# A change to a kernel

A Trainium2 kernel in raw Bass. Each change is traced through the code before it is run; then its result is given, and at the end why.

## The inputs

From the reference program:

~~~python
D_MODEL = 1024
BATCH = 1
SEQ = 256
DEPTH = 2
CTX_LEN = 256
GRID_W = 64
EPS = 1e-6
ADA_CHUNKS = 9
D_FF = 2816
FFN_RESIDUAL_WEIGHT = 0.5
D_MIX = D_MODEL
MLA_HEADS = 8
NOPE_DIM = 64
ROPE_DIM = 32
AXIS_DIM = ROPE_DIM // 2
QK_HEAD_DIM = NOPE_DIM + ROPE_DIM
V_HEAD_DIM = 64
Q_LORA = 384
KV_LORA = 256
ATT_WIDTH = MLA_HEADS * V_HEAD_DIM
ROPE_BASE = 10000.0
Q_BLOCK = 128
SG_GROUPS = 4
SG_GROUP_DIM = 64
SG_WIDTH = SG_GROUPS * SG_GROUP_DIM
CHUNK = 128
CONV_WIDTH = 256
CONV_K = 3
OFF_KV = Q_LORA
OFF_KPE = OFF_KV + KV_LORA
OFF_SG = OFF_KPE + ROPE_DIM
OFF_CONV = OFF_SG + 2 * SG_WIDTH
MIX_IN_DIM = OFF_CONV + 3 * CONV_WIDTH
HEAD_DIM = 64
D_MIX_2 = D_MODEL
D_MLSTM = D_MIX_2 // 2
D_NA = D_MIX_2 - D_MLSTM
H_MLSTM = D_MLSTM // HEAD_DIM
H_NA = D_NA // HEAD_DIM
N_GATE = 4 * H_MLSTM
D_IN = 4 * D_MLSTM + 3 * D_NA + N_GATE
MLSTM_CHUNK = 64
NA_ROWS_MAX = 8
NA_COLS = 16
D_FF_2 = 4 * D_MODEL
N_MOD = 6
F_BIAS_LO = 3.0
F_BIAS_HI = 6.0
_drawn_inputs = setup_inputs
def setup_inputs(seed=0):
    out = dict(first_inputs(seed))
    for name, value in second_inputs(seed + 1).items():
        if name != "x":
            out[name + "_2"] = value
    return out
def setup_inputs(seed=0):
    import zlib
    import numpy as np
    out = dict(_drawn_inputs(seed))
    spreads = {}
    factors = {'g_ffn1': 8.0,
     'g_mix': 5.236,
     'g_q_lat': 8.0,
     'g_kv_lat': 6.754,
     'g_q_head': 8.0,
     'g_k_head': 8.0,
     'g_sgu': 55.233,
     'b_spatial': 50.897,
     'g_out': 5.562,
     'g_ffn2': 8.0,
     'norm1_g_2': 6.916,
     'mlstm_norm_g_2': 64.0,
     'rpb_2': 50.088,
     'norm2_g_2': 4.84,
     'final_g_2': 8.116}
    for name, (base, spread) in spreads.items():
        noise = np.random.default_rng([zlib.crc32(name.encode()), seed]).standard_normal(out[name].shape)
        drawn = base * np.exp(spread * noise) if base else spread * noise
        out[name] = jnp.asarray(drawn.astype(out[name].dtype))
    for name, factor in factors.items():
        out[name] = (out[name] * factor).astype(out[name].dtype)
    return out
~~~

## The kernel

This version passes the check below. Parts that the changes do not touch are left out, as marked.

~~~python
from collections import namedtuple
from contextlib import ExitStack
import numpy as np
import concourse.bass as bass
from concourse import mybir
P = 128
D = 1024
DC = D // P
LAT, CTX = 256, 256
TOK = LAT + CTX
HALVES = ((0, LAT, 0), (LAT, TOK, 1))
EPS = 1e-6
GRID_W = 64
D_FF = 2816
PAIRS = D_FF // P
Q_LORA, KV_LORA, ROPE = 384, 256, 32
NOPE, QK, VD = 64, 96, 64
HEADS = 8
# ... lines 19 to 22 left out
ADA_AT = tuple(sum(ADA[:l]) for l in range(4))
D_MLP = 4 * D
MC = D_MLP // P
HD = 64
# ... lines 27 to 30 left out
NEG = -1.0e30
# ... lines 32 to 40 left out
DOWN_PLACE = {"P1": (0, 0), "P6": (0, 1), "P5": (1, 0), "P4": (1, 1), "P2": (2, 0), "P3": (2, 1)}
BANK_ENDS = ("P6", "P7", "P4", "P2")
PLACE = {"P1": (0, 0), "P2": (0, 1), "P3": (1, 0), "P7": (1, 1), "P5": (2, 0), "P6": (2, 1)}
# ... lines 44 to 48 left out
IDLE_BANK = 3
FED_BESIDE = {("ffn1", 0): (5, 2), ("ffn2", 0): (5, 2), ("ffn1", 1): (5, 2), ("mlp", 2): (3, 4)}
FED_RING = 4
SHORT_SETS = 4
U_SWIGLU, U_DOWN = 2 * PAIRS, PAIRS
MIX_FM = QC + KC + 1 + 6 + 2
FM_BEFORE = QC + KC + 1
AT_GATE, AT_SGU, AT_KEYS, AT_QUERIES, AT_CV = FM_BEFORE, (FM_BEFORE + 2, FM_BEFORE + 4), FM_BEFORE + 3, FM_BEFORE + 5, FM_BEFORE + 8
CV_ORDER = ((1, 0), (2, 0), (1, 1), (2, 1), (0, 0), (0, 1))
CV_BEFORE, CV_HEADS = 1, 5
CV_BESIDE = len(CV_ORDER) - CV_BEFORE
AT_VALUES = AT_CV + CV_BEFORE
U_MIX = AT_VALUES + 1
UPS = tuple([("key", c) for c in range(4)] + [("rope", r) for r in range(2)] + [("nope", c) for c in range(4)])
# ... lines 63 to 68 left out
EARLY_ROWS, LATE_ROWS = (0, 1, 2, 4, 5, 6), (3, 7)
EARLY_TILES, NEXT_TILES, LAST_TILES = (6, 7), (2, 3, 4), (0, 5, 1)
# ... lines 71 to 79 left out
def param_columns():
    at, off = {}, 0
    def put(key, width):
        nonlocal off
        at[key] = (off, width)
# ... lines 85 to 93 left out
    put("b_ada", sum(ADA) * DC)
    put("cond", DC * 4)
    return at, off
COLS, N_COLS = param_columns()
CONSTS = {}
_off = 0
for _name, _w in (("ident", P), ("ones", P), ("ada_sel", 8), ("row_sel", 63),
                  ("rot1", P), ("cos1", LAT), ("sin1", LAT),
                  ("pick_nope", 64), ("pick_rope", 64), ("pick_pe", 32), ("key_rows", 64),
                  ("rot2", P), ("cos2", LAT), ("sin2", LAT)):
    CONSTS[_name] = (_off, _w)
# ... lines 105 to 111 stand in the diff
Phase = namedtuple("Phase", ("kind", "at", "layer", "what", "tokens", "tiles", "blocks", "chunks", "pieces",
                             "shifted", "which", "n", "src", "glu_end", "ada"), defaults=(None,) * 12 + (0,))
class NormSpec:
    pass
def make_plan():
    count = dict.fromkeys(COUNTED, 0)
    count["glu"] = 2
    count["evac"] = 4
    count["ada"] = count["turn"] = 1
    plan = []
    def phase(kind, **more):
        adds = more.pop("adds")
        ph = Phase(kind=kind, at=Counts(**count), **more)
        for key, n in adds.items():
            count[key] += n
        plan.append(ph)
        return ph
# ... lines 129 to 137 stand in the diff
        norm(which, DC, tokens, tokens // LAT, True, layer)
        phase("up7", layer=layer, which=which, tokens=tokens, ada=ada, n=PAIRS,
              adds=dict(unit=U_SWIGLU, fed=ada, silu=PAIRS, glu=PAIRS, ada=ada, turn=min(ada, 1), prep=PAIRS, comb=4, fold=PAIRS,
                        folding=PAIRS))
        phase("down7", layer=layer, which=which, tokens=tokens, n=PAIRS, src="hidden", glu_end=count["glu"], ada=beside_down,
              adds=dict(unit=U_DOWN, h=2 * DC, prep=PAIRS, dfold=4, step=PAIRS - 2))
    phase("ada", blocks=2, adds=dict(unit=DC, ada=2, turn=2))
    for l in range(2):
        tokens = TOK if l == 0 else LAT
# ... lines 147 to 149 left out
        norm("mix", DC, TOK, 2, True, l)
        phase("mix_in", layer=l, tokens=tokens, tiles=tiles,
              adds=dict(unit=U_MIX, acc=MIX_FM + tiles, evac=MIX_FM + tiles, up=len(UPS)))
        norm("q_lat", QC, tokens, 1, False, l)
        norm("kv_lat", KC, TOK, 1, False, l)
        phase("values", layer=l, tokens=tokens, adds=dict(values=4))
        phase("gating", layer=l, tokens=tokens, tiles=tiles, adds=dict(sg=1))
        norm("sg", 2, tokens, 1, False, l)
        norm("cv", 2, tokens, 1, False, l)
        phase("heads", layer=l, tokens=tokens, tiles=tiles,
              adds=dict(unit=CV_BESIDE, head=HEADS, headtile=HEADS * tiles))
        norm("attn", 4, tokens, 1, False, l)
        phase("mix1", layer=l, which="mix", tokens=tokens, n=U_OUT, adds=dict(unit=U_OUT, out=4, h=DC * halves))
        swiglu(l, "ffn2", tokens)
    for l in range(2, 4):
        tokens = TOK if l == 2 else LAT
        halves, tiles = tokens // LAT, tokens // P
        norm("norm1", DC, TOK, 2, True, l)
        phase("gates", layer=l, adds=dict(unit=1 + 2 * 4, gates=1))
        phase("pairs", layer=l, tokens=tokens, tiles=tiles, adds=dict(pair=HP, pairtile=2 * HP * tiles))
        phase("mix2", layer=l, which="mix2", tokens=tokens, n=U_OUT, adds=dict(unit=U_OUT, out=4, h=DC * halves))
        norm("norm2", DC, tokens, tokens // LAT, True, l)
        ada, beside_down = FED_BESIDE.get(("mlp", l), (0, 0))
        phase("up7", layer=l, which="mlp", tokens=tokens, n=MC // 2, ada=ada,
              adds=dict(unit=MC, ada=ada, turn=min(ada, 1), fed=ada, glu=MC // 2, prep=MC // 2, comb=4, fold=MC // 2))
        phase("down7", layer=l, which="mlp", tokens=tokens, n=MC, src="hidden", glu_end=count["glu"],
              ada=beside_down, adds=dict(unit=MC, h=2 * DC, prep=MC, dfold=4, step=MC - 2))
    norm("final", DC, LAT, 1, False, 4)
    return plan, count
PLAN, TOTAL = make_plan()
FED_MLP = next(ph.at.ada - 1 for ph in PLAN if ph.kind == "up7" and ph.which == "mlp")
LATENT_ONLY = {ADA_AT[1] + v for v in range(5, ADA[1])} | {ADA_AT[3] + v for v in range(2, ADA[3])}
FED = [ph.at.ada - 1 + b for ph in PLAN if ph.kind in ("up7", "norm") for b in range(ph.ada)]
def build(nc, stream, scale_w, fed_w, pair_m, pair_n, na_bias, sg_w, masks, consts, params, xT, ctxT, ctx2T, outT):
    units = TOTAL["unit"]
    with ExitStack() as ctx:
        def sb(name, shape):
            return ctx.enter_context(nc.sbuf_tensor(name, shape, F32))
        def sem(name):
            return ctx.enter_context(nc.semaphore(name))
# ... lines 190 to 196 left out
        mod = sb("mod", [P, sum(ADA) * DC * 4])
        gain = sb("gain", [P, 16])
        gate = sb("gate", [P, 16])
        eps = sb("eps", [P, 1])
        root_table = sb("root_table", [1, 1])
        sa = sb("sa", [P, 2, TOK])
        std = sb("std", [P, P])
        rstd = sb("rstd", [P, 3, P])
# ... lines 205 to 244 left out
        PS = ctx.enter_context(nc.psum_tensor("PS", [P, 8, 512], F32))
        qlat, kvlat = arena[:, 0:3, :], arena[:, 3:5, :]
        cv = arena[:, 5:11, :]
# ... lines 248 to 251 left out
        sq = arena[:, 24:32, :]
# ... lines 253 to 297 left out
        ident, ones = const("ident"), const("ones")
# ... lines 299 to 311 left out
        ada_done = sem("ada_done")
        fed_in = [sem(f"fed_in{r}") for r in range(FED_RING)]
        fed_used = sem("fed_used")
        acc_ready = sem("acc_ready")
        acc_evacuated = sem("acc_evacuated")
        silu_done = sem("silu_done")
        glu_done = sem("glu_done")
        out_ready = sem("out_ready")
        h_ready = sem("h_ready")
        norm_sq = sem("norm_sq")
# ... lines 322 to 327 stand in the diff
        norm_shifted = sem("norm_shifted")
        dve_chain = sem("dve_chain")
        act_chain = sem("act_chain")
        sg_var = sem("sg_var")
        sg_std = sem("sg_std")
        sg_v = sem("sg_v")
        sg_mixed = sem("sg_mixed")
        sg_done = sem("sg_done")
        cv_done = sem("cv_done")
# ... lines 337 to 422 left out
        def normed(eng, ph):
            end = PLAN[PLAN.index(ph) + 1].at
            eng.wait_ge(norm_out, end.nout)
            if end.nshift > ph.at.nshift:
                eng.wait_ge(norm_shifted, end.nshift)
        def halves_of(ph):
            half = ph.tokens // 2
            return (0, half, 0), (half, ph.tokens, ph.tokens // LAT - 1)
        def norm_spec(ph):
            l = ph.layer
            s = NormSpec()
            s.dim = ph.chunks * P
            s.pieces = halves_of(ph) if ph.pieces == 2 else ((0, ph.tokens, 0),)
            s.group = 2 * ph.pieces
            if ph.shifted:
                s.src = h
                s.dst = xn
                s.bank = norm_bank(ph)
                k = {"ffn1": 0, "mix": 1, "ffn2": 2, "norm1": 0, "norm2": 1}[ph.what]
                s.scale = mod_of(l, 3 * k + 1)
                s.blocks = ADA_AT[l] + 3 * k + 2
                s.g = col({"ffn1": "g_ffn1", "mix": "g_mix", "ffn2": "g_ffn2", "norm1": "norm1_g",
                           "norm2": "norm2_g"}[ph.what], l, 0, DC)
                s.gain = lambda c, cnd: gain[:, 2 * c + cnd:2 * c + cnd + 1]
                s.shift = lambda c, cnd: mod_of(l, 3 * k)[:, c, cnd:cnd + 1]
            elif ph.what == "final":
                s.src, s.dst, s.bank = h, xn, norm_bank(ph)
                s.gain = lambda c, cnd: col("final_g", None, c)
            else:
                src, name, j, s.bank = {"q_lat": (qlat, "g_q_lat", 0, 4), "kv_lat": (kvlat, "g_kv_lat", 0, 5),
                                        "attn": (merged[:, 0:4, :], "g_out", 0, ATTN_BANK),
                                        "sg": (merged[:, 4:6, :], "g_out", 4, 4),
                                        "cv": (merged[:, 6:8, :], "g_out", 6, 0)}[ph.what]
                s.src = s.dst = src
                s.gain = lambda c, cnd: col(name, l, j + c)
            return s
        def beside(ph):
            i = PLAN.index(ph)
            return PLAN[i + 1:i + 8]
        def made_beside(ph):
            return ph.kind in ("values", "gating") or ph.kind == "norm" and ph.what in ("q_lat", "kv_lat", "sg", "cv")
        def squares(ph):
            if ph.what == "final" or ph.what == "norm1" and ph.layer == 3:
                return mix[:, 1280:5376].rearrange("p (c n) -> p c n", n=TOK)
            at = {"q_lat": 25, "kv_lat": 28, "sg": 21, "cv": 23, "attn": 0}.get(ph.what, 24)
            return arena[:, at:at + ph.chunks, :]
        def norm_bank(ph):
            before = [q for q in PLAN[:PLAN.index(ph)] if q.kind in ("down7", "mix1", "mix2")]
# ... lines 471 to 476 stand in the diff
            block, part = divmod(j - 2, 4)
            return block if part == 3 and 0 <= block < ph.ada else None
        def fed_bank_row(bank, block):
            return PS[:, bank, :].rearrange("p (c j h r) -> p h c j r", c=4, j=2, h=2)[:, :, :, :, block]
        def fed_slices(n):
            return fed_ring2 if FED[n] >= FED_MLP else fed_ring
        def fed_sums_of(n):
            if FED[n] < FED_MLP:
                return fed_sums[n % 2]
# ... lines 486 to 497 left out
        def down_at(ph, j, product):
            return 4 * (ph.at.dfold + j) + BANK_ENDS.index(product) + 1
        def down_region(ph, b, product):
            if product == "P7":
                return PS[:, 6 + b, 0:ph.tokens // 2]
            bank, half = 3 * b + DOWN_PLACE[product][0], DOWN_PLACE[product][1]
            return PS[:, bank, half * HALF:half * HALF + ph.tokens // 2]
        def chunk_order(ph):
            if ph.shifted or ph.what == "final":
                if ph.at.h and last_down(ph).kind == "down7":
                    return (1, 0, 3, 2, 5, 4, 7, 6)
            return tuple(range(ph.chunks))
        def region(ph, b, product):
            if product == "P4":
                bank, half = 6, b
            else:
                bank, half = 3 * b + PLACE[product][0], PLACE[product][1]
            return PS[:, bank, half * HALF:half * HALF + ph.tokens // 2]
        def halved(ph, row):
            return [row[:, a:b] for a, b, cnd in halves_of(ph)]
        def hidden_halves(ph, c):
            return halved(ph, hidden[:, c, :])
        def sums_of(ph, j):
            if ph.kind == "down7":
                return [*halved(ph, fold1[:, j % 2, :]), *halved(ph, fold2[:, j % 2, :])]
            if ph.which == "mlp":
                return [*hidden_halves(ph, 2 * j), *hidden_halves(ph, 2 * j + 1)]
            return [*halved(ph, sa[:, j % 2, :]), *hidden_halves(ph, j)]
# ... lines 526 to 531 left out
        def in_a_row(ph):
            i = PLAN.index(ph)
            if i + 1 < len(PLAN) and PLAN[i + 1].kind == "norm":
                return []
            first = i
            while PLAN[first - 1].kind == "norm":
                first -= 1
            return PLAN[first:i + 1]
# ... lines 540 to 545 left out
        def spot_of(x, per):
            return next(s for s in range(2 * per + 1) if x < 3 * DC * (s + 1) // (2 * per + 1))
        def neighbour_share(spot, per):
            return sum(SHARES[per][:spot])
        def neighbour_spot(x, per):
            return next(n for n in range(per) if x < neighbour_share(2 * n + 2, per))
# ... lines 552 to 562 left out
        def last_down(ph):
            return [q for q in PLAN[:PLAN.index(ph)] if q.kind in ("down7", "mix1", "mix2")][-1]
# ... lines 565 to 567 left out
        def _(sp):
            for at, src in ((0, xT), (LAT, ctxT)):
                sp.dma_start(h[:, :, at:at + LAT], src.rearrange("(c p) t -> p c t", p=P)).then_inc(x_in, 16)
# ... lines 571 to 583 left out
            for c in range(DC):
                sp.wait_ge(norm_scaled, TOTAL["scaled"] - DC + c + 1)
# ... lines 586 to 588 left out
        def _(pool):
            for ph in PLAN:
                if ph.kind == "up7" and ph.ada:
                    last = PLAN[PLAN.index(ph) - 1]
                    if last.at.nout:
                        pool.wait_ge(norm_sum, last.at.sum + 1)
# ... lines 595 to 604 left out
                if ph.kind == "gating" and ph.layer == 1:
                    pool.wait_ge(sg_done, ph.at.sg)
# ... lines 607 to 613 left out
                if ph.kind == "norm" and ph.what == "q_lat" and ph.layer == 1:
                    pool.wait_ge(norm_scaled, ph.at.scaled)
# ... lines 616 to 619 left out
                if ph.kind == "pairs":
# ... lines 621 to 623 left out
                    def arow(i, e):
                        if i:
                            pool.wait_ge(pm_w, i * per + N0 - 1 + e)
                        for d in range(2):
                            row = 32 * d + 2 * i + e
                            pool.dma_start(arows[e][d], gate_sums[row:row + 1, :].broadcast_to([P, TOK]))\
# ... lines 630 to 651 left out
        def _(pe):
# ... lines 653 to 656 left out
            def ada_units(ph, block, k):
# ... lines 658 to 660 left out
                for kk in range(2):
                    if block == 0:
                        w = ring[:, unit_in(ph.at.unit, k + kk), :]
# ... lines 664 to 666 left out
                    for half in range(2):
                        q = 32 * (2 * kk + half)
                        m = pe.matmul(PS[q:q + 32, banks[0], :], cond[:, k + kk, :], w[:, half * 512:half * 512 + 512],
                                      start=k == 0, stop=k == DC - 2)
                        if half == 0 and block == 0:
# ... lines 672 to 674 left out
            def fed_sum(ph, block, bank):
                if block == 0:
                    pe.wait_ge(ada_done, ph.at.ada)
                pe.wait_ge(fed_used, DC * (ph.at.fed + block + 1))
                sums = fed_sums_of(ph.at.fed + block)
                both = [b for b in range(ph.ada) if FED[ph.at.fed + b] not in LATENT_ONLY]
# ... lines 681 to 685 left out
            def fed_turn(ph, bank):
                pe.wait_ge(ada_row, ph.at.turn + 1)
                for c in range(4):
                    m = pe.transpose(PS[:, bank, c * P:(c + 1) * P], adarow[:, c * P:(c + 1) * P], ident)
# ... lines 690 to 708 left out
            def norm(ph):
                s = norm_spec(ph)
                if ph == PLAN[1]:
                    return
                if ph.what == "attn":
                    return attn_norm(ph)
                pe.wait_ge(norm_std, ph.at.std)
                if s.bank == 2 and s.src is h:
                    pe.wait_ge(h_ready, last_down(ph).at.h + 12)
                norm_sums(ph)
                if ph.ada:
                    pe.wait_ge(h_ready, ph.at.h)
# ... lines 721 to 735 stand in the diff
            def norm_sums(ph, chunks=None):
                s = norm_spec(ph)
                order = chunk_order(ph)
                for n in chunks or range(ph.chunks):
                    c = order[n]
                    pe.wait_ge(norm_sq, ph.at.sq + n + 1)
                    for t in range(ph.tokens // P):
                        m = pe.matmul(PS[32 * t:32 * t + 32, s.bank, 0:P], ones[:, 0:32],
                                      squares(ph)[:, c, t * P:(t + 1) * P], start=n == 0, stop=n == ph.chunks - 1)
                if n == ph.chunks - 1:
                    m.then_inc(norm_sum, 1)
# ... lines 747 to 757 stand in the diff
                last = PLAN[PLAN.index(ph) - 1]
                if k == DC - 2 and last.ada:
                    fed_turn(last, 6)
                pe.wait_ge(norm_out, last.at.nout + (k + 1) * last.pieces)
            def fm_unit(s, bank, tokens, first=None, counted=True):
                for k in range(DC):
                    if first:
                        xn_in(first, k)
                    m = pe.matmul(PS[:, bank, 0:tokens], ring[:, s, k * P:(k + 1) * P], xn[:, k, 0:tokens],
# ... lines 767 to 779 left out
            def up7(ph):
                last = PLAN[PLAN.index(ph) - 1]
                half = ph.tokens // 2
# ... lines 783 to 785 left out
                def begin(j, name):
                    if name == "P1":
                        unit_in(ph.at.unit, unit_at(ph, j))
# ... lines 789 to 796 left out
                    if name in ("P7", "P5", "P6", "P4") and j < 2:
                        pe.wait_ge(seven_comb, ph.at.comb + ("P7", "P5", "P6", "P4").index(name) + 1)
                def chunk(j, name, k):
                    b, at = j % 2, unit_at(ph, j)
                    s0, s1 = (ph.at.unit + at) % RING, (ph.at.unit + at + 1) % RING
                    if j == 0 and name in ("P1", "P2"):
                        pe.wait_ge(norm_out, last.at.nout + k + 1 + 4 * (name == "P2"))
                    part = slice(k * P, (k + 1) * P)
                    upper = slice(512 + k * P, 512 + (k + 1) * P)
                    weights, moving = {
                        "P1": (ring[:, s0, part], xn[:, k, 0:half]),
                        "P2": (ring[:, s0, upper], xn[:, 4 + k, 0:half]),
                        "P3": (pair_s4[:, b, part], xn[:, 4 + k, half:ph.tokens]),
                        "P7": (ring[:, s1, part], comb3[:, k, :]),
                        "P5": (pair_s1[:, b, part], xn[:, k, half:ph.tokens]),
# ... lines 812 to 861 left out
            def down7(ph):
# ... lines 863 to 887 left out
                def half_step(g, i, np_):
                    last, before = i + 1 == steps, np_ and i + 2 == steps
# ... lines 890 to 938 left out
            def mix_in(ph):
                q, kv, val, gat, sgn, cvn, hd = beside(ph)
                made = [0]
                def bank_of(a):
                    pe.wait_ge(acc_evacuated, ph.at.evac + a - 1)
# ... lines 944 to 960 left out
                narrow_unit(unit_in(ph.at.unit, FM_BEFORE - 1), bank_of(made[0]), NOPE, TOK).then_inc(acc_ready, 1)
# ... lines 962 to 966 left out
                for t in range(ph.tiles):
                    gate_tile(t)
                    if t == 0:
                        pe.wait_ge(acc_evacuated, ph.at.evac + FM_BEFORE)
# ... lines 971 to 975 left out
                unit = lambda j: unit_in(ph.at.unit, j)
# ... lines 977 to 1021 left out
                pe.wait_ge(norm_scaled, sgn.at.scaled)
# ... lines 1023 to 1053 left out
                for t in range(4):
                    if t < 2:
                        pe.wait_ge(acc_evacuated, ph.at.evac + made[0] - 1 + t)
# ... lines 1057 to 1073 left out
            def turn_queries(ph):
                rows = 32 * ph.tiles
# ... lines 1076 to 1096 left out
            def gating(ph):
                pe.wait_ge(sgw_in, 16 * (ph.at.sg + 1))
                pe.wait_ge(ada_done, ph.at.ada)
                pe.wait_ge(sg_v, ph.at.sg + 1)
# ... lines 1101 to 1107 left out
            def heads(ph):
                tiles, H0, T0 = ph.tiles, ph.at.head, ph.at.headtile
                mixing = PLAN[PLAN.index(ph) - 7]
                cvn, attn, out = (PLAN[PLAN.index(ph) + e] for e in (-1, 1, 2))
# ... lines 1112 to 1115 left out
                evac = mixing.at.evac + FM_BEFORE + tiles + 2 + CV_BEFORE
# ... lines 1117 to 1135 left out
                def convolved(u, k):
                    if k == 0 and u >= 2:
                        pe.wait_ge(acc_evacuated, evac + u - 1)
# ... lines 1139 to 1145 left out
                def beside(i, spot):
# ... lines 1147 to 1153 left out
                    elif i == CV_HEADS:
                        if spot == 0:
                            pe.wait_ge(norm_scaled, cvn.at.scaled)
                            pe.wait_ge(acc_evacuated, evac + CV_BESIDE)
# ... lines 1158 to 1161 left out
                        if spot == SPOTS - 1:
                            pe.wait_ge(norm_sq, cvn.at.sq + 4)
                            norm_sums(cvn)
                    elif i == CV_HEADS + 1:
# ... lines 1166 to 1168 left out
                        if spot == first:
                            pe.wait_ge(norm_scaled, attn.at.scaled)
# ... lines 1171 to 1229 left out
            def mix1(ph):
                tiles = [m_ for m_ in range(DC) if m_ != NORM_TILE]
                for k in range(2):
                    pe.wait_ge(norm_scaled, ph.at.scaled - 4 + k + 1)
                    for m_ in tiles:
                        mix1_row(ph, k, m_)
                pe.wait_ge(norm_scaled, ph.at.scaled)
# ... lines 1237 to 1247 left out
            def gates(ph):
# ... lines 1249 to 1260 left out
                def product(mixer, name):
# ... lines 1262 to 1271 left out
                    if name in ("P7", "P5", "P6", "P4") and mixer == 0:
                        pe.wait_ge(v_comb, 4 * G + ("P7", "P5", "P6", "P4").index(name) + 1)
# ... lines 1274 to 1332 left out
            def pairs(ph):
# ... lines 1334 to 1397 left out
                def iteration(i, last):
# ... lines 1399 to 1412 left out
                    after = PLAN[PLAN.index(ph) + 1]
                    rows = [(k, m_) for m_ in EARLY_TILES for k in EARLY_ROWS]
                    def beside(spot):
# ... lines 1416 to 1418 left out
                        for k, m_ in rows[len(rows) * spot // spots:len(rows) * (spot + 1) // spots]:
                            m = mix2_row(after, k, m_)
                            if (k, m_) == rows[0]:
# ... lines 1422 to 1453 left out
            run = dict(ada=ada, norm=norm, mix_in=mix_in, heads=heads, mix1=mix1, gates=gates, pairs=pairs, up7=up7,
# ... lines 1455 to 1459 left out
        def _(act):
# ... lines 1461 to 1480 left out
                    ada_copy(ph, block)
            def square(ph, c):
                act.activation(squares(ph)[:, c, 0:ph.tokens], norm_spec(ph).src[:, c, 0:ph.tokens], ACT.Square)\
                    .then_inc(norm_sq, 1)
            def std_of(ph):
                s = norm_spec(ph)
                act.wait_ge(norm_sum, ph.at.sum + 1)
                if ph.at.rstd:
                    act.wait_ge(norm_rstd, ph.at.rstd)
# ... lines 1490 to 1495 stand in the diff
                    act.wait_ge(norm_sum, ph.at.sum)
                link(act.activation(root_table[:, :], eps[0:1, :], ACT.Sqrt))
                for c in chunk_order(ph):
# ... lines 1499 to 1505 stand in the diff
                    act.wait_ge(attn_done, ph.at.head + CREDIT)
                    square(ph, 3)
                    std_of(ph)
                    return
                if ph != PLAN[1]:
                    stats(ph)
                if before_seven(ph):
                    for e, (a, b, cnd) in enumerate(s.pieces):
                        for c in range(ph.chunks):
                            if e == 0:
                                norm_copy(ph, c)
# ... lines 1517 to 1523 stand in the diff
                    n = 0
                    for c in range(ph.chunks):
                        norm_copy(ph, c)
                        for a, b, cnd in s.pieces:
                            n += 1
                            act.wait_ge(norm_scaled, ph.at.scaled + n)
                            act.activation(s.dst[:, c, a:b], s.dst[:, c, a:b], ACT.Identity, bias=s.shift(c, cnd))\
                                .then_inc(norm_out, 1)
            def copy7(ph, j):
# ... lines 1533 to 1535 left out
            def up7(ph):
                def silu(j):
# ... lines 1538 to 1540 left out
                for j in range(ph.n):
# ... lines 1542 to 1545 left out
                    if j and ph.which != "mlp":
                        silu(j - 1)
                if ph.which != "mlp":
                    silu(ph.n - 1)
# ... lines 1550 to 1555 left out
            def mix_in(ph):
                q, kv, val, gat, sgn, cvn, hd = beside(ph)
                copied = [0]
                def bank_in():
                    a = copied[0]
                    copied[0] += 1
                    act.wait_ge(acc_ready, ph.at.acc + a + 1)
                    return PS[:, MIX_BANKS[a % 2], :]
                def copied_all():
                    act.wait_ge(acc_evacuated, ph.at.evac + copied[0])
# ... lines 1566 to 1577 left out
                link(act.activation(root_table[:, :], eps[0:1, :], ACT.Sqrt))
                copy(key_parts, TOK)
                std_of(q)
                std_of(kv)
                act.wait_ge(keys_made, ph.layer + 1)
                act.activation(rotary_keys, PS[64:P, 7, :], ACT.Copy, scale=col("g_k_head", ph.layer)[64:128, :])
# ... lines 1584 to 1587 left out
                def up(n):
# ... lines 1589 to 1592 left out
                    if kind == "key":
                        act.activation(keys_raw[c], out, ACT.Copy, scale=col("g_keys", ph.layer))
                    elif kind == "rope":
                        act.activation(rotary[c][:, 0:cols], out, ACT.Copy, scale=gqs[:, 1:2])
                    else:
                        for e in range(2):
                            rows = slice(64 * e, 64 * e + 64)
                            act.activation(queries[2 * c + e][0:64, 0:cols], out[rows], ACT.Copy, scale=gqs[rows, 0:1])
# ... lines 1601 to 1603 left out
                def head_roots(j, tiles):
                    rows = 32 * tiles
# ... lines 1606 to 1609 left out
                    act.activation(hstd[0:rows, j, :], PS[0:rows, SUMS_BANK, j * P:(j + 1) * P], ACT.Sqrt,
                                   bias=eps[0:rows, :], scale=1.0 / QK).then_inc(head_std, 1)
# ... lines 1612 to 1616 left out
                act.wait_ge(sg_var, gat.at.sg + 1)
                act.activation(sgt[:, 1, 0:4 * ph.tiles], sgt[:, 1, 32:32 + 4 * ph.tiles], ACT.Sqrt, bias=eps[:, :],
                               scale=1.0 / 64).then_inc(sg_std, 1)
# ... lines 1620 to 1630 left out
                act.wait_ge(sg_done, gat.at.sg + 1)
# ... lines 1632 to 1642 left out
            def exps(ph, i, t):
                k = 0 if t < 2 else LAT
                act.wait_ge(max_ready, i * ph.tiles + (ph.at.headtile + t + 1))
                act.activation(probs[:, t % 2, k:TOK], PS[:, 2 + t % 2, k:TOK], ACT.Exp, bias=nmax[:, t:t + 1],
                               scale=query_rstd[:, 32 * t + i:32 * t + i + 1], accum_out=rsum[:, t:t + 1])\
                    .then_inc(exp_done, 1)
            def heads(ph):
                tiles, T0 = ph.tiles, ph.at.headtile
                mixing = PLAN[PLAN.index(ph) - 7]
                cvn, attn = (PLAN[PLAN.index(ph) + e] for e in (-1, 1))
                acc = mixing.at.acc + FM_BEFORE + tiles + 2 + CV_BEFORE
# ... lines 1654 to 1662 left out
                def convolved(u):
                    j, cb = CV_ORDER[CV_BEFORE + u]
                    act.wait_ge(acc_ready, acc + u + 1)
# ... lines 1666 to 1698 left out
            def gates(ph):
# ... lines 1700 to 1704 left out
                act.activation(g_soft, g_soft, ACT.Ln, bias=1.0).then_inc(gate_softplus, 1)
                for mixer in range(2):
# ... lines 1707 to 1709 left out
                    if mixer == 0:
                        act.wait_ge(gate_rows, G + 1)
                        act.activation(g_guard, g_guard, ACT.Exp, scale=-1.0).then_inc(gate_guard, 1)
# ... lines 1713 to 1715 left out
                act.activation(cols[:, :, 0, :], turned[:, :, 0, :], ACT.Copy, scale=-1.0).then_inc(gate_cols, 1)
                act.activation(cols[:, :, 1, :], turned[:, :, 1, :], ACT.Copy).then_inc(gate_cols, 1)
            def pairs(ph):
# ... lines 1719 to 1743 left out
                def weigh_one(i, n, d):
# ... lines 1745 to 1751 left out
                    for j, key in enumerate(KEYS[t]):
                        k = 4 - len(KEYS[t]) + j
                        cols = slice(k * P, (k + 1) * P)
                        if k == TRI[t]:
                            src = ltris[e][d][:, key * P:(key + 1) * P]
# ... lines 1757 to 1773 left out
                def weighed(i, t, e, d, at):
                    return act.activation((wt0, qkn)[e][:, d, at[0]], arows[e][d][:, at[1]], ACT.Exp,
                                          bias=lead(i, t, e, d))
                def exps(i, n):
# ... lines 1778 to 1781 left out
                    act.activation(probs[:, n % 2, cols], PS[:, na_bank(n), cols], ACT.Exp,
                                   bias=small[:, 32 + n:33 + n], accum_out=small[:, 40 + n:41 + n])\
                        .then_inc(na_exp, 1)
                def iteration(i, last):
# ... lines 1786 to 1804 left out
                    for n in range(per):
# ... lines 1806 to 1810 left out
                        if n == 0:
# ... lines 1812 to 1816 left out
                            else:
                                act.activation(memory_std[:, 0:T], PS[:, 1, 0:T], ACT.Sqrt, bias=eps[:, :],
                                               scale=1.0 / HD).then_inc(pm_std, 1)
# ... lines 1820 to 1841 left out
            run = dict(ada=ada, norm=norm, mix1=lambda ph: None, mix2=lambda ph: None, mix_in=mix_in, up7=up7, down7=down7,
# ... lines 1843 to 1847 left out
        def _(dve):
# ... lines 1849 to 1869 left out
            dve.memset(eps[:, :], EPS).then_inc(setup_done, 1)
            dve.sem_inc(glu_done, 2)
            dve.sem_inc(acc_evacuated, 4)
            dve.sem_inc(ada_row, 1)
            dve.sem_inc(ada_done, 1)
            for s in (attn_done, pm_acc, na_acc, pair_done):
                dve.sem_inc(s, CREDIT)
            dve.wait_ge(params_in, 32)
            def ada_add(ph, block, i=0, bank=ADA_BANKS[1]):
# ... lines 1879 to 1881 left out
                bias = par[:, bass.ds(i * DC + (ob + DC * first), DC)]
                dve.wait_ge(ada_turned, i + (first + 1))
                tt(out.rearrange("p (h c j) -> p h c j", h=2, c=4),
                   PS[:, bank, 0:32].rearrange("p (c h j) -> p h c j", c=4, h=2),
                   bias.rearrange("p (h c j) -> p h c j", h=2, j=1).broadcast_to([P, 2, 4, 4]),
                   ALU.add).then_inc(ada_done, 1)
            def fed_adds(ph, bank):
                ob, _ = COLS["b_ada"]
                dve.wait_ge(ada_turned, ph.at.turn)
                for n in range(ph.ada):
# ... lines 1892 to 1896 left out
                    bias = par[:, ob + DC * at:ob + DC * at + DC].rearrange("p (h c j) -> p h c j", h=2, j=1)
                    tt(out, fed_bank_row(bank, n)[:, :, :, 0:width], bias.broadcast_to([P, 2, 4, width]), ALU.add)\
                        .then_inc(ada_done, 1)
            def ada(ph):
                first = PLAN[1]
                s = norm_spec(first)
                dve.wait_ge(norm_std, 1)
                dve.reciprocal(rstd[:, 0, :], std[:, :]).then_inc(norm_rstd, 1)
                dve.wait_ge(norm_spread, 1)
                for c in range(0, first.chunks, 4):
                    link(tt(s.dst[:, c:c + 4, :], s.src[:, c:c + 4, :],
                            PS[:, s.bank:s.bank + 1, :].broadcast_to([P, 4, TOK]), ALU.mult))
                for block in range(ph.blocks):
                    ada_add(ph, block)
            def norm(ph):
                s = norm_spec(ph)
                if ph.shifted:
                    dve.wait_ge(ada_done, s.blocks + 1)
                    if ph.at.scaled:
                        dve.wait_ge(norm_scaled, ph.at.scaled)
                    if ph.at.nout:
                        dve.wait_ge(norm_out, ph.at.nout)
# ... lines 1919 to 1947 stand in the diff
                                .then_inc(norm_shifted, 1)
                    if ph.ada:
                        fed_adds(ph, 6)
                    if ph.pieces == 2:
                        up7_prep(following, 1)
                    return
                for q in in_a_row(ph):
                    s = norm_spec(q)
                    dve.wait_ge(norm_spread, q.at.rstd + 1)
                    for c in range(q.chunks):
                        for a, b, cnd in s.pieces:
                            stt(s.dst[:, c, a:b], s.src[:, c, a:b], s.gain(c, cnd), PS[:, s.bank, a:b],
                                ALU.mult, ALU.mult).then_inc(norm_scaled, 1)
                if ph.ada:
                    fed_adds(ph, 6)
            fed = [0, 0]
            def feed(n):
                for _ in range(n):
                    block, at = divmod(fed[0], 2 * DC)
                    k, j = divmod(at, 2)
                    fed[0] += 1
# ... lines 1969 to 1981 left out
                    else:
                        if j == 0 and not latent_only:
                            marked(fed[1])
# ... lines 1985 to 1987 left out
                    if j == 0 and not latent_only:
                        fed[1] = mark(ins)
                    else:
                        ins.then_inc(fed_used, 1)
            def weights_here(ph, j):
                u = ph.at.unit + j
# ... lines 1994 to 2039 left out
            def up7_mult(ph, j):
# ... lines 2041 to 2044 left out
                else:
                    dve.wait_ge(silu_done, ph.at.silu + j + 1)
# ... lines 2047 to 2077 left out
            def down7_prep(ph, t):
# ... lines 2079 to 2082 left out
                before = t - (2 if ph.tokens == TOK else SHORT_SETS)
# ... lines 2084 to 2087 left out
                elif before >= 0:
                    dve.wait_ge(seven_step, ph.at.step + before + (1 if before < steps else 0))
# ... lines 2090 to 2206 left out
            def mix_in(ph):
# ... lines 2208 to 2210 left out
                def root(ph_, place):
                    rows = ph_.tokens // 4
                    dve.wait_ge(norm_std, ph_.at.std + 1)
                    dve.reciprocal(rstd[0:rows, place, :], std[0:rows, :]).then_inc(norm_rstd, 1)
                def scale(ph_):
                    s = norm_spec(ph_)
                    dve.wait_ge(norm_spread, ph_.at.rstd + 1)
                    for c in range(ph_.chunks):
                        stt(s.dst[:, c, 0:ph_.tokens], s.src[:, c, 0:ph_.tokens], s.gain(c, 0),
                            PS[:, s.bank, 0:ph_.tokens], ALU.mult, ALU.mult).then_inc(norm_scaled, 1)
# ... lines 2221 to 2227 left out
                dve.wait_ge(acc_evacuated, ph.at.evac + gates_at)
# ... lines 2229 to 2239 left out
                dve.wait_ge(sg_std, gat.at.sg + 1)
                link(dve.reciprocal(sgt[:, 1, 64:64 + 4 * n], sgt[:, 1, 0:4 * n]))
                if gat.at.sg:
                    dve.wait_ge(sg_mixed, gat.at.sg)
                for e in range(2):
                    src = sgv[:, 0:n, :].rearrange("p t (g e c) -> p t g e c", e=2, c=64)[:, :, :, e, :]
                    r = sgt[:, 1, 64:64 + 4 * n].rearrange("p (t g e) -> p t g e", e=2, g=2)[:, :, :, e:e + 1]\
                        .broadcast_to([P, n, 2, 64])
                    dst = vpad[:, 0:n, :, :].rearrange("p t (g e) c -> p t g e c", e=2)[:, :, :, e,
# ... lines 2249 to 2253 left out
                dve.wait_ge(sg_mixed, gat.at.sg + 1)
# ... lines 2255 to 2272 left out
                def head_roots(j, rows):
                    dve.wait_ge(head_std, 2 * l + 2 - j)
                    dve.reciprocal(hrstd[0:rows, j, :], hstd[0:rows, j, :]).then_inc(head_rstd, 1)
# ... lines 2276 to 2288 left out
            def keys_normed(ph, i):
                rows = slice(64 * (i % 2), 64 * (i % 2) + 64)
                dve.wait_ge(key_spread, ph.at.head + i + 1)
                tt(hkeys[64:QK, i % 2, :], rotary_keys[0:QK - 64, :], PS[64:QK, 1, :], ALU.mult)
                tt(hkeys[0:64, i % 2, :], keys_raw[i // 2][rows, :], PS[rows, 1, :], ALU.mult).then_inc(key_ready, 1)
# ... lines 2294 to 2299 left out
            def heads(ph):
# ... lines 2301 to 2303 left out
                evac = mixing.at.evac + FM_BEFORE + tiles + 2
                part = lambda j, cb: cv[:, 2 * j + cb, 0:ph.tokens].rearrange("p (s t) -> p s t", s=hs)
                conv_out = lambda cb: merged[:, 6 + cb, 0:ph.tokens].rearrange("p (s t) -> p s t", s=hs)
                def taps(cb, first):
                    z, y = zc[:, cb, 0:hs, :], conv_out(cb)
                    w = lambda k: col("w_conv", l, 3 * cb + k)
                    if first:
                        dve.wait_ge(acc_evacuated, evac + 2 * cb + 2)
# ... lines 2312 to 2319 left out
                def gated():
                    dve.wait_ge(acc_evacuated, evac + len(CV_ORDER))
# ... lines 2322 to 2324 left out
                def convolution_norm():
                    s = norm_spec(cvn)
                    rows = cvn.tokens // 4
                    dve.wait_ge(norm_std, cvn.at.std + 1)
                    dve.reciprocal(rstd[0:rows, 0, :], std[0:rows, :]).then_inc(norm_rstd, 1)
                    dve.wait_ge(norm_spread, cvn.at.rstd + 1)
                    for c in range(cvn.chunks):
                        stt(s.dst[:, c, 0:cvn.tokens], s.src[:, c, 0:cvn.tokens], s.gain(c, 0),
                            PS[:, s.bank, 0:cvn.tokens], ALU.mult, ALU.mult).then_inc(norm_scaled, 1)
# ... lines 2334 to 2373 left out
            def gates(ph):
# ... lines 2375 to 2385 left out
                def value_sums(mixer):
# ... lines 2387 to 2390 left out
                    def add(n, out, name, other):
                        dve.wait_ge(v_made, done + PRODUCTS.index(name) + 1)
# ... lines 2393 to 2407 left out
                dve.wait_ge(norm_out, last.at.nout + 2 * DC)
# ... lines 2409 to 2443 left out
            def pairs(ph):
# ... lines 2445 to 2501 left out
                def iteration(i, last):
# ... lines 2503 to 2525 left out
                    dve.reciprocal(small[:, 48:48 + per], small[:, 40:40 + per]).then_inc(na_rinv, 1)
# ... lines 2527 to 2623 left out
def neighbour_bias(rpb):
# ... lines 2625 to 2630 left out
    bias = np.where(inside, rpb[:, dr, dc], np.float32(NEG))
# ... lines 2632 to 2640 left out
    cut = np.cumsum([Q_LORA, KV_LORA, ROPE, 2 * SG])
    ada = np.concatenate([unit_ada(w_ada[0]), unit_ada(w_ada[1]), unit_ada(w_ada_2[0]), unit_ada(w_ada_2[1])])
# ... lines 2643 to 2657 left out
    for ph in PLAN:
# ... lines 2659 to 2714 left out
    return dict(pair_m=np.concatenate(pair_m), pair_n=np.concatenate(pair_n), na_bias=np.concatenate(na_bias),
                masks=scan_masks(), stream=stream, scale_w=scale_w, fed_w=ada[FED].reshape(-1, P, UNIT), sg_w=sg_w, consts=consts,
                params=params,
                xT=np.ascontiguousarray(x[0].T), ctxT=np.ascontiguousarray(ctx[0].T),
                ctx2T=np.ascontiguousarray(ctx_2[0].T))
# ... lines 2720 to 2729 left out
~~~

## The check

Each version is built for the chip and then run in the instruction-level simulator with its race detector on. The run must end, and the outputs must be finite and agree with the reference within bounds. A version can fail by a data race, a semaphore race, a deadlock, NaN or inf, wrong values, a read of memory that it has not written, or a refusal by the build. The simulator fills memory that was never written with NaN and refuses most reads of bytes that still belong to an earlier tile.

## Change 1, to the kernel above

~~~diff
--- before.py
+++ after.py
@@ -105,7 +105,7 @@
     _off += _w
 N_CONSTS = _off
 FIRST_CONSTS = CONSTS["rot1"][0]
-COUNTED = ("unit", "acc", "evac", "silu", "glu", "out", "h", "sq", "sum", "std", "rstd", "scaled", "nout", "nshift", "ada", "turn",
+COUNTED = ("unit", "acc", "evac", "silu", "glu", "out", "h", "sq", "sum", "std", "rstd", "half", "scaled", "nout", "nshift", "ada", "turn",
            "sg", "up", "head", "headtile", "gates", "pair", "pairtile", "values",
            "fed", "prep", "comb", "fold", "folding", "step", "dfold")
 Counts = namedtuple("Counts", COUNTED)
@@ -129,9 +129,10 @@
     def norm(what, chunks, tokens, pieces, shifted, layer):
         n = chunks * pieces
         wide = ({"norm2": "mlp"}.get(what, what), layer) in SEVEN
+        halved = what not in ("q_lat", "kv_lat", "sg", "cv", "attn") and len(plan) > 1
         ada = plan[-1].ada if plan[-1].kind == "down7" else 0
         return phase("norm", what=what, chunks=chunks, tokens=tokens, pieces=pieces, shifted=shifted, layer=layer,
-                     ada=ada, adds=dict(ada=ada, turn=min(ada, 1), fed=ada, sq=chunks, sum=1, std=1, rstd=1, scaled=4 if wide else n, nout=0 if not shifted else n - 2 if wide and pieces == 2 else n,
+                     ada=ada, adds=dict(ada=ada, turn=min(ada, 1), fed=ada, sq=chunks, sum=1, std=1, rstd=1, half=int(halved), scaled=(5 if pieces == 2 else 4) if wide else n, nout=0 if not shifted else n - 2 if wide and pieces == 2 else n,
                            nshift=2 if wide and pieces == 2 else 0))
     def swiglu(layer, which, tokens):
         ada, beside_down = FED_BESIDE.get((which, layer), (0, 0))
@@ -322,6 +323,8 @@
         norm_sum = sem("norm_sum")
         norm_std = sem("norm_std")
         norm_rstd = sem("norm_rstd")
+        norm_std_half = sem("norm_std_half")
+        norm_rstd_half = sem("norm_rstd_half")
         norm_spread = sem("norm_spread")
         norm_scaled = sem("norm_scaled")
         norm_out = sem("norm_out")
@@ -471,6 +474,13 @@
             return 2 if before and before[-1].kind == "down7" else out_bank(0)
         def before_seven(ph):
             return PLAN.index(ph) + 1 < len(PLAN) and PLAN[PLAN.index(ph) + 1].kind == "up7"
+        def scaled_groups(ph, piece):
+            if ph.pieces == 2:
+                return ((0, 2), (2, 2), (4, 4)) if piece == 0 else ((0, 4), (4, 4))
+            return ((0, 2), (2, 2), (4, 2), (6, 2))
+        def scaled_by(ph, piece, c):
+            before = len(scaled_groups(ph, 0)) if piece else 0
+            return before + 1 + next(n for n, (at, size) in enumerate(scaled_groups(ph, piece)) if c < at + size)
         def unit_at(ph, j):
             return 2 * j
         def fed_block(ph, j):
@@ -721,15 +731,17 @@
                     for block in range(ph.ada // 2):
                         fed_sum(ph, block, 5)
                 else:
-                    busy(IDLE_BANK, (512, 256))
-                for n, q in enumerate(in_a_row(ph)):
-                    pe.wait_ge(norm_rstd, q.at.rstd + 1)
-                    spread(rstd[:, n, :], norm_spec(q).bank, q.tokens).then_inc(norm_spread, 1)
+                    busy(IDLE_BANK, (512,))
+                pe.wait_ge(norm_std, ph.at.std + 1)
+                pe.wait_ge(norm_rstd_half, ph.at.half + 1)
+                spread(rstd[:, 0, :], s.bank, ph.tokens, 0, P // 2)
+                pe.wait_ge(norm_rstd, ph.at.rstd + 1)
+                spread(rstd[:, 0, :], s.bank, ph.tokens, P // 2, P).then_inc(norm_spread, 1)
                 if ph.ada:
                     for block in range(ph.ada // 2, ph.ada):
                         fed_sum(ph, block, 5)
                 else:
-                    busy(IDLE_BANK, (512, 512))
+                    busy(IDLE_BANK, (512, 256))
             def busy(bank, columns):
                 for n in columns:
                     pe.matmul(PS[:, bank, 0:n], ident, cst[:, 0:n], start=True, stop=True)
@@ -747,11 +759,11 @@
             def norm_roots(ph, place):
                 pe.wait_ge(norm_rstd, ph.at.rstd + 1)
                 spread(rstd[:, place, :], norm_spec(ph).bank, ph.tokens).then_inc(norm_spread, 1)
-            def spread(src, bank, tokens):
+            def spread(src, bank, tokens, a=0, b=P):
                 rows = tokens // 4
                 for t in range(tokens // P):
-                    m = pe.matmul(PS[:, bank, t * P:(t + 1) * P],
-                                  ident[0:rows, 32 * t:32 * t + 1].broadcast_to([rows, P]), src[0:rows, :],
+                    m = pe.matmul(PS[:, bank, t * P + a:t * P + b],
+                                  ident[0:rows, 32 * t:32 * t + 1].broadcast_to([rows, P]), src[0:rows, a:b],
                                   start=True, stop=True)
                 return m
             def xn_in(ph, k):
@@ -1490,6 +1502,15 @@
                 rows = ph.tokens // 4
                 act.activation(std[0:rows, :], PS[0:rows, s.bank, 0:P], ACT.Sqrt, bias=eps[0:rows, :],
                                scale=1.0 / s.dim).then_inc(norm_std, 1)
+            def std_in_halves(ph):
+                s = norm_spec(ph)
+                act.wait_ge(norm_sum, ph.at.sum + 1)
+                act.wait_ge(norm_rstd, ph.at.rstd)
+                rows = ph.tokens // 4
+                act.activation(std[0:rows, 0:P // 2], PS[0:rows, s.bank, 0:P // 2], ACT.Sqrt, bias=eps[0:rows, :],
+                               scale=1.0 / s.dim).then_inc(norm_std_half, 1)
+                act.activation(std[0:rows, P // 2:P], PS[0:rows, s.bank, P // 2:P], ACT.Sqrt, bias=eps[0:rows, :],
+                               scale=1.0 / s.dim).then_inc(norm_std, 1)
             def stats(ph):
                 s = norm_spec(ph)
                 if ph.at.sum:
@@ -1499,7 +1520,10 @@
                     if s.src is h:
                         h_wait(act, ph, c)
                     square(ph, c)
-                std_of(ph)
+                if ph == PLAN[1]:
+                    std_of(ph)
+                else:
+                    std_in_halves(ph)
             def norm(ph):
                 s = norm_spec(ph)
                 if ph.what == "attn":
@@ -1517,7 +1541,7 @@
                             late = e and c >= DC - 2
                             if late and ph != PLAN[1]:
                                 continue
-                            act.wait_ge(norm_scaled, ph.at.scaled + 2 * e + c // s.group + 1)
+                            act.wait_ge(norm_scaled, ph.at.scaled + scaled_by(ph, e, c))
                             act.activation(s.dst[:, c, a:b], s.dst[:, c, a:b], ACT.Identity, bias=s.shift(c, cnd),
                                            scale=s.gain(c, cnd)).then_inc(norm_shifted if late else norm_out, 1)
                 elif ph.shifted:
@@ -1919,29 +1943,28 @@
                     link(stt(gain.rearrange("p (c j) -> p c j", j=2), s.scale, 1.0,
                              s.g.rearrange("p (c o) -> p c o", o=1).broadcast_to([P, DC, 2]), ALU.add, ALU.mult))
                 if ph == PLAN[1]:
-                    dve.sem_inc(norm_scaled, 4)
+                    dve.sem_inc(norm_scaled, 5)
                     up7_prep(PLAN[2], 0)
                     up7_prep(PLAN[2], 1)
                     return
                 if before_seven(ph):
                     following = PLAN[PLAN.index(ph) + 1]
                     up7_prep_first(following, 0)
+                rows = ph.tokens // 4
+                dve.wait_ge(norm_std_half, ph.at.half + 1)
+                dve.reciprocal(rstd[0:rows, 0, 0:P // 2], std[0:rows, 0:P // 2]).then_inc(norm_rstd_half, 1)
                 dve.wait_ge(norm_std, ph.at.std + 1)
-                rows = ph.tokens // 4
-                place = 0
-                while PLAN[PLAN.index(ph) - 1 - place].kind == "norm":
-                    place += 1
-                dve.reciprocal(rstd[0:rows, place, :], std[0:rows, :]).then_inc(norm_rstd, 1)
+                dve.reciprocal(rstd[0:rows, 0, P // 2:P], std[0:rows, P // 2:P]).then_inc(norm_rstd, 1)
                 if before_seven(ph):
                     dve.wait_ge(norm_spread, ph.at.rstd + 1)
                     for e, (a, b, cnd) in enumerate(s.pieces):
-                        for c in range(0, ph.chunks, s.group):
-                            tt(s.dst[:, c:c + s.group, a:b], s.src[:, c:c + s.group, a:b],
-                               PS[:, s.bank:s.bank + 1, a:b].broadcast_to([P, s.group, b - a]), ALU.mult)\
+                        for c, group in scaled_groups(ph, e):
+                            tt(s.dst[:, c:c + group, a:b], s.src[:, c:c + group, a:b],
+                               PS[:, s.bank:s.bank + 1, a:b].broadcast_to([P, group, b - a]), ALU.mult)\
                                 .then_inc(norm_scaled, 1)
                     up7_prep_second(following, 0)
                     if ph.pieces == 2:
-                        dve.wait_ge(norm_scaled, ph.at.scaled + 4)
+                        dve.wait_ge(norm_scaled, ph.at.scaled + scaled_by(ph, 1, DC - 1))
                         for c in range(DC - 2, DC):
                             row = s.dst[:, c, a:b]
                             dve.tensor_scalar(row, row, s.gain(c, cnd), s.shift(c, cnd), ALU.mult, ALU.add)\
~~~

### Trace

1. Hunks in order.
- COUNTED gains `half`.
- `norm` in the plan adds `half=int(halved)`. `halved` is false for q_lat, kv_lat, sg, cv, attn and for the norm made when `len(plan)` is 1. `scaled` for wide norms becomes 5 with two pieces and stays 4 with one.
- Two semaphores are new: `norm_std_half` and `norm_rstd_half`.
- `scaled_groups` and `scaled_by` are new.
- The PE norm now waits on `norm_std` and `norm_rstd_half`, spreads columns 0:64 of each tile, waits on `norm_rstd`, then spreads 64:128. The dummy matmul widths in bank 3 change.
- `spread` takes a column range a:b.
- ACT gets `std_in_halves`, chosen by `stats` for every norm but PLAN[1]. The ACT shift waits use `scaled_by`.
- The DVE norm increments `norm_scaled` by 5 at PLAN[1], takes reciprocals in two halves at place 0, and groups the multiplies by `scaled_groups`.

2. The count at the start. PLAN[0] is the ada phase, so the first `norm` call has `len(plan) == 1` and `half` adds 0. ACT skips `stats` there (`if ph != PLAN[1]`) and runs it inside ada through `std_of`, and DVE ada waits `norm_std` 1 with a full reciprocal. No half semaphore moves, so the count of 0 matches.

3. Scaled counts with two pieces. Piece 0 has groups (0,2), (2,2), (4,4). Hence c=0 gives 1, c=3 gives 2, c=7 gives 3. Piece 1 has (0,4), (4,4), so c=0 gives 3+1=4 and c=7 gives 5. DVE emits 3+2=5 increments and the plan adds 5. PLAN[1] has `wide` true and its `sem_inc` is 5. With one piece the groups are four pairs: 4 increments, and the plan adds 4. The last-two-chunk path waits for `scaled_by(ph, 1, 7)` = 5, which covers the multiply of chunks 4..7 before chunks 6 and 7 are rewritten. These counts agree.

4. The new operands. With tokens 512, `rows` is 128, and t=3 writes PS[:, bank, 384:448] and then 448:512. Source columns are 0:64 and 64:128 of rstd. Each matmul stays within one bank with start=True; nothing accumulates, so clearing written bits of the bank costs nothing, as the Trainium skill's PSUM page says `first_mm` clears bits and not data. The reciprocals are SBUF to SBUF fp32 and the Sqrt reads PSUM on ScalarE, all legal.

5. Does PE overwrite sums while ACT still reads them? PE's first spread writes columns 0:64 of the same bank that ACT's second Sqrt reads at 64:128. That would be a same-bank collision. `pe.wait_ge(norm_std, ph.at.std + 1)` precedes the spread, and `norm_std` rises on ACT's second activation, after which both reads are finished. This closes it.

6. Are std and rstd reused safely? ACT waits `norm_rstd` at `ph.at.rstd` before writing std; that count is given by the second reciprocal of the preceding norm. The first half's reciprocal of that preceding norm was issued earlier on the strict FIFO DVE, and PE's wait on `norm_rstd_half` observed it before the spread that led to everything later. For rstd, the old spread was followed by `norm_spread`, which DVE waited on before multiplying. Closed.

7. The removed `place` loop. It yielded the number of adjacent earlier norms. Norms using the generic path are mix, norm1, ffn, norm2 and final, each after down7 or mix1/mix2, plus possibly attn after heads. All have place 0. PE's `rstd[:, 0, :]` agrees.

8. Which norms enter the DVE function? `made_beside` covers q_lat, kv_lat, sg and cv only. `attn` is not in it. The printed DVE `norm(ph)` begins with `s = norm_spec(ph)` and `if ph.shifted:`; it has no test for `attn`, unlike PE (`return attn_norm(ph)`) and ACT. An unshifted norm falls to the reciprocals and then to `for q in in_a_row(ph)`, whose 4 increments of `norm_scaled` are what mix1 expects with `ph.at.scaled - 4 + k + 1`. DVE's dispatch and lines 2334 to 2373 are left out, so another place for attn is not excluded, but none is visible.

9. Trace attn of layer 0 through it. Earlier norms with half: mix (PLAN[1] has none), so `ph.at.half` is 1. DVE now does `dve.wait_ge(norm_std_half, ph.at.half + 1)`, value 2. Who raises it to 2? ACT for attn runs `square(ph, 3)`, `std_of(ph)`, `return`. `std_of` increments only `norm_std`; `norm_std_half` rises solely in `std_in_halves`, called from `stats`, which attn never reaches. The value remains 1.

10. Can a later phase supply it? The next `stats` is ffn2 layer 0 on ACT. It waits through `h_wait` for h, made after mix1's matmuls. PE mix1 waits `norm_scaled` for attn's chunks, and those increments come from DVE after the blocked wait. PE `attn_norm` also needs `norm_rstd` from the same DVE function. The cycle is DVE waits ACT(ffn2), ACT waits h, h waits PE mix1, PE waits DVE. Nothing breaks it.

11. Remaining check: final. It is not excluded, so `half` adds 1; ACT reaches it through `stats`, and DVE and PE through the generic path. Its 8 scaled increments fit `TOTAL["scaled"] - DC`. Sound.

12. Ranking. Counts, bank order and shapes close. The remaining fault is attn: excluded from `half` and from the split Sqrt, yet apparently passing through a DVE function that waits unconditionally on `norm_std_half`. If DVE dispatches attn there, it is certain on every schedule and is met at the first layer. The forecast is a deadlock, with the unseen dispatch as the doubt.

Verdict before the run: it deadlocks (chance of passing: 17 in 100).

### Result

The version deadlocked.

~~~text
DeadlockException: Deadlock detected!
simulate(): machine quiescent with 35 timeline(s) still parked — deadlock:
  core 0 I-16217: parked on SemWait { wait: SyncWait { sync_type: semaphore, id: 138, ant_name: Some("h_ready"), wait_mode: sem_ge_imm, wait_value: Some(18), wait_reg: None }, receive_overhead_ns: 8 }
  core 0 I-19811: parked on SemWait { wait: SyncWait { sync_type: semaphore, id: 143, ant_name: Some("norm_std_half"), wait_mode: sem_ge_imm, wait_value: Some(2), wait_reg: None }, receive_overhead_ns: 7 }
[cut]
~~~

## Trying a fix

Steps 8 to 10 found it. `norm_std_half` parked at `wait_value: Some(2)` is DVE's `ph.at.half + 1` for layer 0's attn; ACT's `std_of` never raises it. `h_ready` at 18 is two past ffn1's 16, rows mix1 cannot make. The printed message is cut.

~~~diff
--- before.py
+++ after.py
@@ -1952,8 +1952,12 @@
                     up7_prep_first(following, 0)
                 rows = ph.tokens // 4
-                dve.wait_ge(norm_std_half, ph.at.half + 1)
-                dve.reciprocal(rstd[0:rows, 0, 0:P // 2], std[0:rows, 0:P // 2]).then_inc(norm_rstd_half, 1)
-                dve.wait_ge(norm_std, ph.at.std + 1)
-                dve.reciprocal(rstd[0:rows, 0, P // 2:P], std[0:rows, P // 2:P]).then_inc(norm_rstd, 1)
+                if ph.what == "attn":
+                    dve.wait_ge(norm_std, ph.at.std + 1)
+                    dve.reciprocal(rstd[0:rows, 0, :], std[0:rows, :]).then_inc(norm_rstd, 1)
+                else:
+                    dve.wait_ge(norm_std_half, ph.at.half + 1)
+                    dve.reciprocal(rstd[0:rows, 0, 0:P // 2], std[0:rows, 0:P // 2]).then_inc(norm_rstd_half, 1)
+                    dve.wait_ge(norm_std, ph.at.std + 1)
+                    dve.reciprocal(rstd[0:rows, 0, P // 2:P], std[0:rows, P // 2:P]).then_inc(norm_rstd, 1)
                 if before_seven(ph):
                     dve.wait_ge(norm_spread, ph.at.rstd + 1)
~~~

Attn gets back one wait on `norm_std` and one whole reciprocal, which match `std_of` and the plan's `rstd=1` and leave `half` unmoved, as `halved` counts it. The other norms keep the split. No semaphore, tile or count is added. The remaining risk is a race or a count slip after attn that the deadlock hid; mix of layer 0 already used the split path before attn, so this weighs little. Chance of passing: 88 in 100.

The patched version passed the check.

The run confirms that attn's DVE norm held the deadlock: the branch changes nothing for any other norm, though 2 is the wait value for layer 0's ffn2 norm too. The patch cures the fault and adds no order. It gives up nothing, since the change kept attn out of `half`. A split Sqrt for attn on ACT, with its plan count, was another place to mend; the patched version was not run on a chip.

## Why change 1 failed

The deciding rule comes from the code: every wait needs an increment that does not depend on it. Before the change, attn's DVE norm waited only on `norm_std` before its reciprocal, and that semaphore both of ACT's paths, `std_of` directly and through `stats`, raise. The new semaphore is raised only in `std_in_halves`, and DVE waited on it for attn too, which takes the other path. A chip would hang too, because no engine can supply the missing increment.

The trace in hindsight. The forecast of a deadlock was right. Step 9 decided it: `at.half` 1, wait value 2, no increment from attn.

Step 6 has a false part, "that count is given by the second reciprocal of the preceding norm". For mix in layer 0 the preceding norm is PLAN[1], whose count comes from the one full reciprocal in DVE's `ada`. The ordering it argued is unaffected.

Step 10's claim that `attn_norm` needs `norm_rstd` rests on left-out lines; the cycle closes without it through `norm_scaled` in mix1. Step 8 left the DVE dispatch open, and the pass of the patched version settles it. The trace named no second fault, and none showed.

To carry over. When one signal is split into two for only some of the phases sharing a function, check for every kind of phase whose consumer waits on the new semaphore that a producer raises it without depending on that wait, early returns included.
